# A change to a kernel

A Trainium2 kernel in raw Bass. Each change is traced through the code before it is run; then its result is given, and at the end why.

## The inputs

From the reference program:

~~~python
D_MODEL = 2048
BATCH = 1
SEQ = 256
DEPTH = 1
HEAD_DIM = 128
N_HEADS_FOX = 8
N_HEADS_MOBA = 8
WIDTH_FOX = N_HEADS_FOX * HEAD_DIM
WIDTH_MOBA = N_HEADS_MOBA * HEAD_DIM
FOX_Q_BLOCK = 128
MOBA_BLOCK = 256
MOBA_TOPK = 3
MOBA_Q_CHUNK = 16
D_FF = -(-(8 * D_MODEL) // (3 * 256)) * 256
ROPE_THETA = 10000.0
RMS_EPS = 1e-6
IN_COLS = 3 * WIDTH_FOX + 3 * WIDTH_MOBA + N_HEADS_FOX + 2 * D_MODEL
kernel_name = "hybrid_fox_moba_gated_swiglu"
_drawn_inputs = setup_inputs
def setup_inputs(seed: int = 0) -> dict:
    key = jax.random.key(seed)
    ks = jax.random.split(key, 12)
    f32 = jnp.float32
    def nrm(k, shape, fan_in):
        return jax.random.normal(k, shape, f32) * (fan_in ** -0.5)
    x = jax.random.normal(ks[0], (BATCH, SEQ, D_MODEL), f32)
    norm_mix = 1.0 + 0.02 * jax.random.normal(ks[1], (DEPTH, D_MODEL), f32)
    w_in = nrm(ks[2], (DEPTH, D_MODEL, IN_COLS), D_MODEL)
    b_forget = (jnp.linspace(1.0, 5.0, N_HEADS_FOX, dtype=f32)[None, :]
                + 0.1 * jax.random.normal(ks[3], (DEPTH, N_HEADS_FOX), f32))
    w_o_fox = nrm(ks[4], (DEPTH, WIDTH_FOX, D_MODEL), WIDTH_FOX)
    w_o_moba = nrm(ks[5], (DEPTH, WIDTH_MOBA, D_MODEL), WIDTH_MOBA)
    w_out = nrm(ks[6], (DEPTH, D_MODEL, D_MODEL), D_MODEL)
    norm_ffn = 1.0 + 0.02 * jax.random.normal(ks[7], (DEPTH, D_MODEL), f32)
    w_gate_up = nrm(ks[8], (DEPTH, D_MODEL, 2 * D_FF), D_MODEL)
    w_down = nrm(ks[9], (DEPTH, D_FF, D_MODEL), D_FF)
    norm_final = 1.0 + 0.02 * jax.random.normal(ks[10], (D_MODEL,), f32)
    return {"x": x, "norm_mix": norm_mix, "w_in": w_in, "b_forget": b_forget,
            "w_o_fox": w_o_fox, "w_o_moba": w_o_moba, "w_out": w_out,
            "norm_ffn": norm_ffn, "w_gate_up": w_gate_up, "w_down": w_down,
            "norm_final": norm_final}
def setup_inputs(seed=0):
    import zlib
    import numpy as np
    out = dict(_drawn_inputs(seed))
    spreads = {}
    factors = {'norm_mix': 7.118, 'norm_ffn': 3.903, 'norm_final': 2.864}
    for name, (base, spread) in spreads.items():
        noise = np.random.default_rng([zlib.crc32(name.encode()), seed]).standard_normal(out[name].shape)
        drawn = base * np.exp(spread * noise) if base else spread * noise
        out[name] = __import__('jax').numpy.asarray(drawn.astype(out[name].dtype))
    for name, factor in factors.items():
        out[name] = (out[name] * factor).astype(out[name].dtype)
    return out
~~~

## The kernel

This version passes the check below. Parts that the changes do not touch are left out, as marked.

~~~python
from contextlib import ExitStack
import concourse.bass as bass
from concourse import mybir
F32 = mybir.dt.float32
F32R = mybir.dt.float32r
ALU = mybir.AluOpType
ACT = mybir.ActivationFunctionType
AX = mybir.AxisListType
P = 128
TOKENS = 256
TT = TOKENS // P
D = 2048
HEAD = 128
HEADS = 8
WIDTH = HEADS * HEAD
D_FF = 5632
EPS = 1e-6
SCALE = float(HEAD) ** -0.5
MASKED = -1e30
COLS = 512
CHUNK_KT = 2
RING = 4
KT = D // P
FF_KT = D_FF // P
BLOCK_KT = COLS // P
IN_STEPS = KT // CHUNK_KT
O_STEPS = HEADS // CHUNK_KT
FF_STEPS = FF_KT // CHUNK_KT
GROUP_HEADS = COLS // HEAD
HALVES = HEADS // GROUP_HEADS
OUT_GROUPS = D // COLS
FF_GROUPS = D_FF // COLS
K_G, Q_G, V_G, GATE0_G, GATE1_G = range(5)
# ... lines 34 to 38 left out
C_FF = C_OUT + OUT_GROUPS * IN_STEPS
C_DOWN = C_FF + FF_GROUPS * 2 * IN_STEPS
CHUNKS = C_DOWN + OUT_GROUPS * FF_STEPS
PAIR_G = {K_G: (2, 1, 0), Q_G: (1, 2, 1), V_G: (0, 2, 1), GATE0_G: (1, 2, 2), GATE1_G: (0, 2, 2)}
PAIRS = (1, 0)
U_MERGE = 2 * PASSES + 1
# ... lines 45 to 50 stand in the diff
        self.number = i * per + base
        self.slot = base % RING
        self.use = i * (per // RING) + base // RING
        self.early = isinstance(self.number, int) and self.number < RING
def columns(i, start=0):
    return bass.ds(i * COLS + start, COLS)
def build(nc, x, norm_mix, w_in, b_forget, w_o_fox, w_o_moba, w_out, norm_ffn, w_gate_up, w_down,
          norm_final, rope_cos, rope_sin, out):
    x_rows = x.rearrange("b (t p) n -> p (b t) n", p=P)
    out_rows = out.rearrange("b (t p) n -> p (b t) n", p=P)
# ... lines 61 to 64 left out
    F_COL = 3 * WIDTH * 2
    GATE_COL = F_COL + HEADS
    with ExitStack() as ctx:
        sem = lambda name: ctx.enter_context(nc.semaphore(name))
        psum = lambda name, shape: ctx.enter_context(nc.psum_tensor(name, shape, F32))
        base = (nc.sbuf_base + 63) // 64 * 64
        at = [base]
        def place(name, shape, dtype=F32, offset=None):
            size = 4
            for n in shape[1:]:
                size *= n
            size = (size + 31) // 32 * 32
            if offset is None:
                offset = at[0]
                at[0] += size
            t = nc.alloc_sbuf_tensor_at(name, shape, dtype, offset=offset)
            return t, offset + size
        weight_raw, _ = place("weight_raw", [P, RING, CHUNK_KT, COLS])
        weight_high, _ = place("weight_high", [P, RING, CHUNK_KT, COLS], F32R)
        weight_low, _ = place("weight_low", [P, RING, CHUNK_KT, COLS], F32R)
        rows, _ = place("rows", [P, TT, D])
        second = at[0]
        o_high, _ = place("o_high", [P, 2 * HEADS, TOKENS], F32R)
        o_low, _ = place("o_low", [P, 2 * HEADS, TOKENS], F32R)
        x2_high, end = place("x2_high", [P, KT, TOKENS], F32R, offset=second)
        x2_low, end = place("x2_low", [P, KT, TOKENS], F32R, offset=end)
        scaled_rows, end = place("scaled_rows", [P, TT, D], offset=second)
        first = at[0]
        x_high, _ = place("x_high", [P, KT, TOKENS], F32R)
        x_low, _ = place("x_low", [P, KT, TOKENS], F32R)
        y_high, end = place("y_high", [P, KT, TOKENS], F32R, offset=first)
        y_low, end = place("y_low", [P, KT, TOKENS], F32R, offset=end)
        gates, _ = place("gates", [P, 2, TT, D])
        k_rows, _ = place("k_rows", [P, TT, COLS])
        q_rows, _ = place("q_rows", [P, TT, COLS])
        v_high, _ = place("v_high", [P, TT, COLS], F32R)
        v_low, _ = place("v_low", [P, TT, COLS], F32R)
        rope_a, _ = place("rope_a", [P, TT, COLS])
        rope_b, _ = place("rope_b", [P, TT, COLS])
        qk_high, _ = place("qk_high", [P, 2, TOKENS], F32R)
        qk_low, _ = place("qk_low", [P, 2, TOKENS], F32R)
        logits, _ = place("logits", [P, 3 * P])
        probs, _ = place("probs", [P, 3 * P])
        p_high, _ = place("p_high", [P, 3 * P], F32R)
        p_low, _ = place("p_low", [P, 3 * P], F32R)
        h_high, end = place("h_high", [P, FF_KT, TOKENS], F32R, offset=first)
        h_low, end = place("h_low", [P, FF_KT, TOKENS], F32R, offset=end)
        merge_a, end = place("merge_a", [P, TT, COLS], offset=end)
        merge_b, end = place("merge_b", [P, TT, COLS], offset=end)
        at[0] = max(at[0], end)
        identity, _ = place("identity", [P, P])
        causal, _ = place("causal", [P, 3 * P])
        up_to, _ = place("up_to", [P, 2 * P], F32R)
        gain_rows, _ = place("gain_rows", [KT, 2, P])
        gains, _ = place("gains", [P, 2, KT])
        w_forget, _ = place("w_forget", [P, KT, HEADS])
        w_forget_high, _ = place("w_forget_high", [P, KT, HEADS], F32R)
        w_forget_low, _ = place("w_forget_low", [P, KT, HEADS], F32R)
# ... lines 123 to 137 stand in the diff
        row_sum, _ = place("row_sum", [P, TT])
        row_sum_inv, _ = place("row_sum_inv", [P, TT])
        ones, _ = place("ones", [P, 2 * P])
        merge = (merge_a, merge_b)
        merge_y, silu, hidden_rows = k_rows, merge_a, merge_b
        final_gain, _ = place("final_gain", [P, D], offset=second + 4 * TT * D)
        acc = [psum(f"acc{n}", [P, TT, COLS]) for n in range(2)]
        turn2 = psum("turn2", [P, 2, COLS])
# ... lines 146 to 152 stand in the diff
        x_landed = [sem(f"x_landed{n}") for n in range(OUT_GROUPS)]
        stored = sem("stored")
        raw_landed = [sem(f"raw_landed{n}") for n in range(RING)]
        raw_free = sem("raw_free")
        high_ready = sem("high_ready")
        chunk_used = sem("chunk_used")
        evacuated = [sem(f"evacuated{n}") for n in range(3)]
        zeroed, consts = sem("zeroed"), sem("consts")
# ... lines 161 to 167 stand in the diff
        forget_vec, forget_act = sem("forget_vec"), sem("forget_act")
        decay_rounded, decay_split = sem("decay_rounded"), sem("decay_split")
        decay_summed, decay_ready = sem("decay_summed"), sem("decay_ready")
        rope_vec = sem("rope_vec")
        qk_in_psum, qk_rounded, qk_split = sem("qk_in_psum"), sem("qk_rounded"), sem("qk_split")
        v_rounded = sem("v_rounded")
        scores_in_psum, scores_masked = sem("scores_in_psum"), sem("scores_masked")
        row_max_ready, exp_done = sem("row_max_ready"), sem("exp_done")
        row_sum_inverted, probs_ready = sem("row_sum_inverted"), sem("probs_ready")
        p_in_psum, p_rounded, p_split = sem("p_in_psum"), sem("p_rounded"), sem("p_split")
        o_in_psum, o_rounded, o_split = sem("o_in_psum"), sem("o_rounded"), sem("o_split")
# ... lines 179 to 185 stand in the diff
        def pair_use(g, it):
            pair, per, n = PAIR_G[g]
            return pair, it * per + n
        block = ctx.enter_context(nc.Block())
        @block.sync
        def _(sp):
            for b in range(OUT_GROUPS):
                piece = slice(b * COLS, (b + 1) * COLS)
# ... lines 194 to 216 left out
            with sp.Fori(1, FF_GROUPS + 1) as n_1:
                for c in range(2 * IN_STEPS):
                    load(Chunk(n_1 - 1, 2 * IN_STEPS, C_FF + c),
                         w_ff_c[c % IN_STEPS][:, :, columns(n_1, D_FF * (c // IN_STEPS) - COLS)])
            with sp.Fori(1, OUT_GROUPS // 2 + 1) as i_1:
# ... lines 222 to 235 stand in the diff
            pool.wait_ge(zeroed, 3)
            pool.affine_select(out=identity[:, :], in_=identity[:, :], compare_op=ALU.not_equal, fill=1.0,
                               base=0, pattern=[[-1, P]], channel_multiplier=1).then_inc(consts, 1)
            for n in (0, 2):
                own = causal[:, n * P:(n + 1) * P]
                pool.affine_select(out=own, in_=own, compare_op=ALU.is_ge, fill=MASKED,
# ... lines 242 to 252 stand in the diff
            act.dma_start(bias_forget[:, :], b_forget.broadcast_to([P, HEADS])).then_inc(small_landed, 16)
# ... lines 254 to 261 stand in the diff
                    act.wait_ge(chunk_used, chunk.number - RING + 1)
                act.activation(weight_high[:, chunk.slot, :, :], weight_raw[:, chunk.slot, :, :], ACT.Copy)\
                   .then_inc(high_ready, 1)
            def round_block(dst, kt, scales, number):
                act.wait_ge(block_turned, number + 1)
                if scales is None:
                    act.activation(dst[:, bass.ds(kt, BLOCK_KT), :],
                                   turn[:, :, :].rearrange("p a (j n) -> p (a j) n", n=TOKENS), ACT.Copy)\
                       .then_inc(block_rounded, 1)
                    return
                for j in range(BLOCK_KT):
# ... lines 273 to 303 stand in the diff
            act.activation(forget[:, 4, :, :], forget[:, 3, :, :], ACT.Ln, bias=1.0).then_inc(forget_act, 1)
            act.wait_ge(rstd_ready, 1)
            def take_out(dst, g, it, half, branch, scales):
                pair, use = pair_use(g, it)
                act.wait_ge(chunk_used, Chunk(half, HALF_STEPS, HALVES * branch * HALF_STEPS
                                              + (g + 1) * IN_STEPS - 1).number + 1)
                for t in range(TT):
                    last = act.activation(dst[:, t, :], acc[pair][:, t, :], ACT.Copy, scale=scales[:, t:t + 1])
                last.then_inc(v_rounded if g == V_G else evacuated[pair], 1)
            def take_out_gate(g, it, half, branch):
                pair, _ = pair_use(g, it)
                act.wait_ge(chunk_used, Chunk(half, HALF_STEPS, HALVES * branch * HALF_STEPS
                                              + (g + 1) * IN_STEPS - 1).number + 1)
                for t in range(TT):
                    last = act.activation(gates[:, branch, t, bass.ds(half * 2 * COLS + COLS * (g - GATE0_G), COLS)],
                                          acc[pair][:, t, :], ACT.Copy, scale=rstd[:, 0, t:t + 1])
                last.then_inc(evacuated[pair], 1)
            for branch in range(2):
                with act.Fori(0, HALVES) as half:
                    it = half + HALVES * branch
                    for s in range(HALF_STEPS):
                        if branch == 0 and s == IN_STEPS - 1:
# ... lines 326 to 335 stand in the diff
                            if at_step == VALUES:
                                act.wait_ge(o_in_psum, head + 1)
                                act.activation(o_high[:, bass.ds(head, 1), :],
                                               ps_o[:, 0:TOKENS].unsqueeze(1), ACT.Copy).then_inc(o_rounded, 1)
# ... lines 340 to 343 left out
                            if at_step == SCORES:
# ... lines 345 to 347 left out
                                act.activation(probs[:, P:3 * P], logits[:, P:3 * P], ACT.Exp,
                                               bias=row_max_neg[:, 1:2], accum_out=row_sum[:, 1:2])\
                                   .then_inc(exp_done, 1)
# ... lines 351 to 356 stand in the diff
            def merge_steps(n, first):
                for s in range(2 * O_STEPS):
# ... lines 359 to 364 left out
                    if s == 2 and not first:
                        round_block(y_high, (n - 1) * BLOCK_KT, None, n + B_MERGE - 1)
                    round_chunk(Chunk(n, 2 * O_STEPS, C_MERGE + s + RING))
# ... lines 368 to 383 stand in the diff
                        if n == 0:
                            round_block(y_high, (OUT_GROUPS - 1) * BLOCK_KT, None, B_OUT - 1)
# ... lines 386 to 392 stand in the diff
                    if s == 0 and first:
                        root(1)
# ... lines 395 to 399 left out
                    if s == IN_STEPS - 1:
                        if first:
                            act.wait_ge(rstd_ready, 2)
                        act.wait_ge(chunk_used, Chunk(n, 2 * IN_STEPS, C_FF + s).number + 1)
                        for t in range(TT):
                            last = act.activation(silu[:, t, :], acc[PAIRS[0]][:, t, :], ACT.Silu,
                                                  scale=rstd[:, 1, t:t + 1])
                        last.then_inc(evacuated[PAIRS[0]], 1)
                    round_chunk(Chunk(n, 2 * IN_STEPS, C_FF + s + RING))
# ... lines 409 to 430 stand in the diff
                dve.wait_ge(high_ready, chunk.number + 1)
                dve.tensor_tensor(weight_low[:, chunk.slot, :, :], weight_raw[:, chunk.slot, :, :],
                                  weight_high[:, chunk.slot, :, :].bitcast(F32), ALU.subtract)\
                   .then_inc(raw_free, 1)
            def rest_of_block(high, low, kt, scales, number):
                dve.wait_ge(block_rounded, number + 1)
                if scales is None:
                    dve.tensor_tensor(low[:, bass.ds(kt, BLOCK_KT), :],
                                      turn[:, :, :].rearrange("p a (j n) -> p (a j) n", n=TOKENS),
                                      high[:, bass.ds(kt, BLOCK_KT), :].bitcast(F32), ALU.subtract)\
                       .then_inc(block_split, 1)
                    return
                for j in range(BLOCK_KT):
                    last = dve.scalar_tensor_tensor(
                        out=low[:, kt + j, :], in0=turn[:, j // 2, (j % 2) * TOKENS:(j % 2 + 1) * TOKENS],
# ... lines 446 to 456 stand in the diff
                dve.wait_ge(norm_act, n + 1)
                dve.reciprocal(y0, root_v).then_inc(norm_vec, 1)
                dve.wait_ge(norm_vec, 4 * n + 2)
                dve.tensor_tensor(t1, y0, y0, ALU.mult).then_inc(norm_vec, 1)
                dve.wait_ge(norm_vec, 4 * n + 3)
# ... lines 462 to 491 stand in the diff
                dve.scalar_tensor_tensor(out=forget[:, 0, t, :], in0=ps_forget[:, t, :], scalar=rstd[:, 0, t:t + 1],
                                         in1=bias_forget[:, :], op0=ALU.mult, op1=ALU.add)\
                   .then_inc((forget_vec, evacuated[0])[t], 1)
            dve.wait_ge(forget_vec, 1)
            dve.wait_ge(evacuated[0], 1)
            dve.tensor_scalar(forget[:, 2, :, :], forget[:, 0, :, :], -1.0, None, ALU.mult).then_inc(forget_vec, 1)
# ... lines 498 to 503 stand in the diff
                                     in1=forget[:, 4, :, :].rearrange("p t h -> p (t h)"),
                                     op0=ALU.max, op1=ALU.add).then_inc(forget_vec, 1)
            for kq in range(2):
                for t in range(TT):
                    for cs in range(2):
                        scale = rstd[:, 0, t:t + 1] if kq == 0 else rstd_q[:, t:t + 1]
# ... lines 510 to 513 left out
            def rotate(dst, g, it, half, branch, kq, turn_no):
                pair, use = pair_use(g, it)
# ... lines 516 to 522 left out
                done = half * 6 + 8 + 3 * turn_no
# ... lines 524 to 528 left out
            for branch in range(2):
                with dve.Fori(0, HALVES) as half:
                    it = half + HALVES * branch
                    for s in range(HALF_STEPS):
# ... lines 533 to 538 left out
                        if branch == 0 and s == IN_STEPS + 1:
                            dve.wait_ge(decay_summed, it + 1)
# ... lines 541 to 543 left out
                            dve.wait_ge(decay_ready, it + 1)
                        if branch == 1 and s == IN_STEPS - 1:
# ... lines 546 to 559 stand in the diff
                            if at_step == VALUES:
                                dve.wait_ge(o_rounded, head + 1)
# ... lines 562 to 588 left out
                            if at_step == SCORES + 1:
                                dve.wait_ge(exp_done, head + 1)
                                dve.reciprocal(row_sum_inv[:, :], row_sum[:, :]).then_inc(row_sum_inverted, 1)
                                dve.wait_ge(row_sum_inverted, head + 1)
# ... lines 593 to 598 stand in the diff
                    if s == 2 and not first:
                        rest_of_block(y_high, y_low, (n - 1) * BLOCK_KT, None, n + B_MERGE - 1)
                    for branch, dst in enumerate(merge):
                        if s == (branch + 1) * O_STEPS - 1:
                            pair = PAIRS[branch]
                            dve.wait_ge(chunk_used, Chunk(n, 2 * O_STEPS, C_MERGE + s).number + 1)
# ... lines 605 to 607 left out
                    if s == 2 * O_STEPS - 1:
                        for pair in PAIRS:
                            dve.wait_ge(evacuated[pair], n + U_MERGE + 1)
                        dve.tensor_tensor(merge_y[:, :, :], merge[0][:, :, :], merge[1][:, :, :], ALU.add)\
                           .then_inc(merged, 1)
                    rest_of_chunk(Chunk(n, 2 * O_STEPS, C_MERGE + s + RING))
# ... lines 614 to 628 stand in the diff
                        if n == 0:
                            rest_of_block(y_high, y_low, (OUT_GROUPS - 1) * BLOCK_KT, None, B_OUT - 1)
# ... lines 631 to 635 left out
            def ff_steps(n, first):
                for s in range(2 * IN_STEPS):
# ... lines 638 to 644 left out
                    if s == 2 * IN_STEPS - 1:
# ... lines 646 to 651 left out
                        last.then_inc(evacuated[PAIRS[1]], 1)
                    rest_of_chunk(Chunk(n, 2 * IN_STEPS, C_FF + s + RING))
# ... lines 654 to 665 stand in the diff
                                          rows[:, :, n * COLS:(n + 1) * COLS], gain, ALU.mult)\
# ... lines 667 to 683 stand in the diff
                        o = acc[pair][:, t, :]
# ... lines 685 to 715 stand in the diff
                pe.wait_ge(evacuated[2], it + 1)
                n = GROUP_HEADS
# ... lines 718 to 825 left out
            def ff_steps(n, first):
                for s in range(2 * IN_STEPS):
                    which, c = divmod(s, IN_STEPS)
# ... lines 829 to 839 left out
                    if c == 0:
                        pe.wait_ge(evacuated[pair], n + U_FF)
                    if s == IN_STEPS - BLOCK_KT // CHUNK_KT and first:
                        pe.wait_ge(block_split, B_FF)
                    multiply(Chunk(n, 2 * IN_STEPS, C_FF + s), x2_high, x2_low, c * CHUNK_KT, pair,
                             c == 0, c == IN_STEPS - 1)
# ... lines 846 to 864 stand in the diff
    import numpy as np
    import concourse.bacc as bacc
    from concourse.bass_utils import run_bass_kernel_spmd
    half = HEAD // 2
# ... lines 869 to 879 left out
~~~

## The check

Each version is built for the chip and then run in the instruction-level simulator with its race detector on. The run must end, and the outputs must be finite and agree with the reference within bounds. A version can fail by a data race, a semaphore race, a deadlock, NaN or inf, wrong values, a read of memory that it has not written, or a refusal by the build. The simulator fills memory that was never written with NaN and refuses most reads of bytes that still belong to an earlier tile.

## Change 1, to the kernel above

~~~diff
--- before.py
+++ after.py
@@ -45,6 +45,7 @@
 U_OUT = U_MERGE + OUT_GROUPS
 U_FF = U_OUT + OUT_GROUPS // 2
 U_DOWN = U_FF + FF_GROUPS
+ACT_RESULT, DVE_RESULT = (0, 3 * D // 8), ((3 * D // 8, 5 * D // 8), (5 * D // 8, D))
 B_MERGE, B_OUT, B_FF = 0, OUT_GROUPS, 2 * OUT_GROUPS
 class Chunk:
     def __init__(self, i, per, base):
@@ -123,15 +124,16 @@
         bias_forget, _ = place("bias_forget", [P, HEADS])
         rope, _ = place("rope", [P, 2, TT, HEAD // 2])
         rope_kq, _ = place("rope_kq", [P, 2, 2, TT, HEAD // 2])
+        forget_turned, _ = place("forget_turned", [HEADS, TOKENS])
         forget, _ = place("forget", [P, 5, TT, HEADS])
         decay_rows, _ = place("decay_rows", [P, TT, HEADS])
         decay_high, _ = place("decay_high", [P, TT, GROUP_HEADS], F32R)
         decay_low, _ = place("decay_low", [P, TT, GROUP_HEADS], F32R)
         decay_sum, _ = place("decay_sum", [P, TT, GROUP_HEADS])
-        squares, _ = place("squares", [P, 3, TT, OUT_GROUPS])
-        mean_square, _ = place("mean_square", [P, 3, TT])
-        norm_tmp, _ = place("norm_tmp", [P, 3, 6, TT])
-        rstd, _ = place("rstd", [P, 3, TT])
+        squares, _ = place("squares", [P, 4, TT, OUT_GROUPS])
+        mean_square, _ = place("mean_square", [P, 4, TT])
+        norm_tmp, _ = place("norm_tmp", [P, 4, 6, TT])
+        rstd, _ = place("rstd", [P, 4, TT])
         eps, _ = place("eps", [P, 1])
         rstd_q, _ = place("rstd_q", [P, TT])
         row_max_neg, _ = place("row_max_neg", [P, TT])
@@ -146,7 +148,8 @@
         acc.append(turn2)
         turn = psum("turn", [P, 2, COLS])
         ps_qk, ps_scores, ps_probs, ps_o = turn[:, 0, :], turn[:, 1, :], turn2[:, 0, :], turn2[:, 1, :]
-        ps_forget = acc[0][:, 0, 0:TT * HEADS].rearrange("p (t h) -> p t h", t=TT)
+        ps_forget_turned = acc[0][0:HEADS, 0, 0:TOKENS]
+        ps_forget = acc[0][:, 1, 0:TT * HEADS].rearrange("p (t h) -> p t h", t=TT)
         ps_gain = acc[1][:, 1, 0:2 * KT].rearrange("p (g k) -> p g k", g=2)
         small_landed, wf_landed, gain_landed, fin_landed = map(
             sem, ("small_landed", "wf_landed", "gain_landed", "fin_landed"))
@@ -161,7 +164,9 @@
         gains_turned = sem("gains_turned")
         x_turned, x_rounded, x_split = sem("x_turned"), sem("x_rounded"), sem("x_split")
         wf_rounded, wf_split = sem("wf_rounded"), sem("wf_split")
-        forget_logits = sem("forget_logits")
+        forget_multiplied, forget_taken, forget_logits = map(
+            sem, ("forget_multiplied", "forget_taken", "forget_logits"))
+        eps_ready = sem("eps_ready")
         squares_ready = sem("squares_ready")
         norm_vec, norm_act = sem("norm_vec"), sem("norm_act")
         squares_summed, rstd_ready, rstd_q_ready = sem("squares_summed"), sem("rstd_ready"), sem("rstd_q_ready")
@@ -179,7 +184,7 @@
         gate_ready = sem("gate_ready")
         merged = sem("merged")
         block_turned, block_rounded, block_split = sem("block_turned"), sem("block_rounded"), sem("block_split")
-        rows_added, final_scaled = sem("rows_added"), sem("final_scaled")
+        tile_done, rows_added, final_scaled = sem("tile_done"), sem("rows_added"), sem("final_scaled")
         result_act, result_dve = sem("result_act"), sem("result_dve")
         def split_count(chunk):
             return chunk.number + RING + 1
@@ -222,14 +227,15 @@
                 for c in range(2 * FF_STEPS):
                     load(Chunk(i_1 - 1, 2 * FF_STEPS, C_DOWN + c),
                          w_down_c[c % FF_STEPS][:, :, bass.ds(i_1 * (2 * COLS) + COLS * (c // FF_STEPS - 2), COLS)])
-            for ready, count, (t, part) in ((result_dve, 1, (1, 0)), (result_act, 1, (0, 0)),
-                                            (result_dve, 2, (1, 1)), (result_dve, 3, (0, 1))):
-                cols = slice(part * D // 2, (part + 1) * D // 2)
-                sp.wait_ge(ready, count)
-                sp.dma_start(out_rows[:, t, cols], scaled_rows[:, t, cols]).then_inc(stored, 16)
-            sp.wait_ge(stored, 16 * 2 * TT)
+            for t in range(TT):
+                for ready, count, (a, b) in ((result_dve, 2 * t + 1, DVE_RESULT[0]), (result_act, t + 1, ACT_RESULT),
+                                             (result_dve, 2 * t + 2, DVE_RESULT[1])):
+                    sp.wait_ge(ready, count)
+                    sp.dma_start(out_rows[:, t, a:b], scaled_rows[:, t, a:b]).then_inc(stored, 16)
+            sp.wait_ge(stored, 16 * 3 * TT)
         @block.gpsimd
         def _(pool):
+            pool.memset(eps[:, :], EPS).then_inc(eps_ready, 1)
             pool.memset(identity[:, :], 0.0).then_inc(zeroed, 1)
             pool.memset(causal[:, :], 0.0).then_inc(zeroed, 1)
             pool.memset(ones[:, 0:2 * P], 1.0).then_inc(zeroed, 1)
@@ -242,11 +248,12 @@
                                    base=0, pattern=[[-1, P]], channel_multiplier=1).then_inc(consts, 1)
             pool.affine_select(out=ones[:, 0:P], in_=ones[:, 0:P], compare_op=ALU.is_ge, fill=0.0,
                                base=0, pattern=[[1, P]], channel_multiplier=-1).then_inc(consts, 1)
-            pool.memset(eps[:, :], EPS).then_inc(consts, 1)
-            pool.wait_ge(consts, 5)
+            pool.wait_ge(consts, 4)
             pool.tensor_copy(up_to[:, :], ones[:, 0:2 * P]).then_inc(consts, 1)
         @block.scalar
         def _(act):
+            act.dma_start(w_forget[:, :, :], w_in.rearrange("l (k p) n -> p (l k) n", p=P)[:, :, F_COL:GATE_COL])\
+               .then_inc(wf_landed, 16)
             for n, g in enumerate((norm_mix, norm_ffn)):
                 act.dma_start(gain_rows[:, n, :], g.rearrange("l (k p) -> (l k) p", p=P))\
                    .then_inc(gain_landed, 16)
@@ -254,8 +261,6 @@
             for n, table in enumerate((rope_cos, rope_sin)):
                 act.dma_start(rope[:, n, :, :], table.rearrange("(t p) d -> p t d", p=P))\
                    .then_inc(small_landed, 16)
-            act.dma_start(w_forget[:, :, :], w_in.rearrange("l (k p) n -> p (l k) n", p=P)[:, :, F_COL:GATE_COL])\
-               .then_inc(wf_landed, 16)
             def round_chunk(chunk):
                 act.wait_ge(raw_landed[chunk.slot], chunk.use * 16 + 16)
                 if not chunk.early:
@@ -273,31 +278,44 @@
                     last = act.activation(dst[:, kt + j, :], turn[:, j // 2, (j % 2) * TOKENS:(j % 2 + 1) * TOKENS],
                                           ACT.Copy, scale=scales[:, kt + j:kt + j + 1])
                 last.then_inc(block_rounded, 1)
-            def root(n):
+            def root(n, t=slice(0, TT)):
                 act.wait_ge(squares_summed, n + 1)
-                act.activation(norm_tmp[:, n, 0, :], norm_tmp[:, n, 5, :], ACT.Sqrt, scale=1.0 / D,
+                act.activation(norm_tmp[:, n, 0, t], norm_tmp[:, n, 5, t], ACT.Sqrt, scale=1.0 / D,
                                bias=eps[:, 0:1]).then_inc(norm_act, 1)
             def load_root_table():
                 act.activation(norm_tmp[:, 0, 4, 0:1], eps[:, 0:1], ACT.Sqrt)
-            act.wait_ge(consts, 6)
+            def square_piece(b):
+                act.wait_ge(x_landed[b], 16)
+                for t in range(TT):
+                    piece = slice(b * COLS, (b + 1) * COLS)
+                    last = act.activation(gates[:, 0, t, piece], rows[:, t, piece], ACT.Square,
+                                          accum_out=squares[:, 0, t, b:b + 1])
+                if b == OUT_GROUPS - 1:
+                    last.then_inc(squares_ready, 1)
+            act.wait_ge(eps_ready, 1)
             load_root_table()
+            act.wait_ge(wf_landed, 16)
+            act.activation(w_forget_high[:, :, :], w_forget[:, :, :], ACT.Copy).then_inc(wf_rounded, 1)
+            square_piece(0)
             act.wait_ge(evacuated[1], 1)
             for b in range(KT // BLOCK_KT):
                 act.wait_ge(x_turned, b + 1)
                 pair = (turn, turn2)[b % 2]
                 for j in range(BLOCK_KT):
                     kt = b * BLOCK_KT + j
-                    last = act.activation(x_high[:, kt, :], pair[:, j // 2, (j % 2) * TOKENS:(j % 2 + 1) * TOKENS],
-                                          ACT.Copy, scale=gains[:, 0, kt:kt + 1])
-                last.then_inc(x_rounded, 1)
-            act.wait_ge(wf_landed, 16)
-            act.activation(w_forget_high[:, :, :], w_forget[:, :, :], ACT.Copy).then_inc(wf_rounded, 1)
-            for c in range(RING):
-                round_chunk(Chunk(0, RING, c))
-            for t in range(TT):
-                last = act.activation(gates[:, 0, t, :], rows[:, t, :], ACT.Square, accum_out=squares[:, 0, t, 0:1])
-            last.then_inc(squares_ready, 1)
+                    act.activation(x_high[:, kt, :], pair[:, j // 2, (j % 2) * TOKENS:(j % 2 + 1) * TOKENS],
+                                   ACT.Copy, scale=gains[:, 0, kt:kt + 1]).then_inc(x_rounded, 1)
+                if b == 1:
+                    square_piece(1)
+            round_chunk(Chunk(0, RING, 0))
+            act.wait_ge(forget_multiplied, 1)
+            act.activation(forget_turned[:, :], ps_forget_turned, ACT.Copy).then_inc(forget_taken, 1)
+            round_chunk(Chunk(0, RING, 1))
+            square_piece(2)
+            square_piece(3)
             root(0)
+            round_chunk(Chunk(0, RING, 2))
+            round_chunk(Chunk(0, RING, 3))
             act.wait_ge(forget_vec, 3)
             act.activation(forget[:, 3, :, :], forget[:, 1, :, :], ACT.Exp, scale=-1.0).then_inc(forget_act, 1)
             act.wait_ge(forget_act, 1)
@@ -326,10 +344,6 @@
                             take_out(k_rows, K_G, it, half, branch, rstd[:, 0, :])
                         if branch == 0 and s == 2 * IN_STEPS - 1:
                             take_out(q_rows, Q_G, it, half, branch, rstd_q)
-                        if s == 3 * IN_STEPS - 1:
-                            take_out(v_high, V_G, it, half, branch, rstd[:, 0, :])
-                        if s == 4 * IN_STEPS - 1:
-                            take_out_gate(GATE0_G, it, half, branch)
                         for h in range(GROUP_HEADS):
                             head = it * GROUP_HEADS + h
                             at_step = s - HEAD_STEPS * h
@@ -351,6 +365,10 @@
                             if at_step == TURN_P:
                                 act.wait_ge(p_in_psum, head + 1)
                                 act.activation(p_high[:, :], ps_probs[:, 0:3 * P], ACT.Copy).then_inc(p_rounded, 1)
+                        if s == 3 * IN_STEPS - 1:
+                            take_out(v_high, V_G, it, half, branch, rstd[:, 0, :])
+                        if s == 4 * IN_STEPS - 1:
+                            take_out_gate(GATE0_G, it, half, branch)
                         if s == HALF_STEPS - 1:
                             take_out_gate(GATE1_G, it, half, branch)
                         round_chunk(Chunk(half, HALF_STEPS, HALVES * branch * HALF_STEPS + s + RING))
@@ -368,16 +386,9 @@
             merge_steps(0, True)
             with act.Fori(1, OUT_GROUPS) as n:
                 merge_steps(n, False)
-            def sum_squares(norm, n, use, by_tile=False):
-                for t in range(TT):
-                    if by_tile and t == 0:
-                        act.wait_ge(rows_added, 1)
-                    else:
-                        act.wait_ge(evacuated[PAIRS[n % 2]], use + n // 2 + 1)
-                    last = act.activation(merge_a[:, t, :], rows[:, t, n * COLS:(n + 1) * COLS], ACT.Square,
-                                          accum_out=squares[:, norm, t, n:n + 1])
-                if n == OUT_GROUPS - 1:
-                    last.then_inc(squares_ready, 1)
+            def sum_squares(sums, t, n):
+                return act.activation(merge_a[:, t, :], rows[:, t, n * COLS:(n + 1) * COLS], ACT.Square,
+                                      accum_out=sums[:, t, n:n + 1])
             for n in range(OUT_GROUPS):
                 for s in range(IN_STEPS):
                     if s == 2:
@@ -386,7 +397,11 @@
                         else:
                             round_block(x2_high, (n - 1) * BLOCK_KT, gains[:, 1, :], B_OUT + n - 1)
                     if s == IN_STEPS - 1:
-                        sum_squares(1, n, U_OUT)
+                        act.wait_ge(evacuated[PAIRS[n % 2]], U_OUT + n // 2 + 1)
+                        for t in range(TT):
+                            last = sum_squares(squares[:, 1, :, :], t, n)
+                        if n == OUT_GROUPS - 1:
+                            last.then_inc(squares_ready, 1)
                     round_chunk(Chunk(n, IN_STEPS, C_OUT + s + RING))
             def ff_steps(n, first):
                 for s in range(2 * IN_STEPS):
@@ -409,22 +424,28 @@
             ff_steps(0, True)
             with act.Fori(1, FF_GROUPS) as n:
                 ff_steps(n, False)
-            round_block(h_high, (FF_GROUPS - 1) * BLOCK_KT, None, B_FF + FF_GROUPS - 1)
             act.wait_ge(chunk_used, C_DOWN)
             act.dma_start(final_gain[:, :], norm_final.rearrange("(a n) -> a n", a=1).broadcast_to([P, D]))\
                .then_inc(fin_landed, 16)
             load_root_table()
             for n in range(OUT_GROUPS):
                 for s in range(FF_STEPS):
-                    if s == FF_STEPS - 1:
-                        sum_squares(2, n, U_DOWN, by_tile=n == OUT_GROUPS - 1)
+                    if n == 0 and s == 2:
+                        round_block(h_high, (FF_GROUPS - 1) * BLOCK_KT, None, B_FF + FF_GROUPS - 1)
+                    if s == FF_STEPS - 1 and n < OUT_GROUPS - 1:
+                        act.wait_ge(evacuated[PAIRS[n % 2]], U_DOWN + n // 2 + 1)
+                        for t in range(TT):
+                            sum_squares(squares[:, 2 + t, :, :], t, n)
                     if C_DOWN + n * FF_STEPS + s + RING < CHUNKS:
                         round_chunk(Chunk(0, RING, C_DOWN + n * FF_STEPS + s + RING))
-            root(2)
-            act.wait_ge(rstd_ready, 3)
-            act.wait_ge(final_scaled, OUT_GROUPS)
-            act.activation(scaled_rows[:, 0, 0:D // 2], scaled_rows[:, 0, 0:D // 2], ACT.Copy,
-                           scale=rstd[:, 2, 0:1]).then_inc(result_act, 1)
+            for t in range(TT):
+                act.wait_ge(rows_added, t + 1)
+                sum_squares(squares[:, 2 + t, :, :], t, OUT_GROUPS - 1).then_inc(squares_ready, 1)
+                root(2 + t, slice(t, t + 1))
+                act.wait_ge(rstd_ready, 3 + t)
+                act.wait_ge(final_scaled, OUT_GROUPS + t)
+                piece = scaled_rows[:, t, slice(*ACT_RESULT)]
+                act.activation(piece, piece, ACT.Copy, scale=rstd[:, 2 + t, t:t + 1]).then_inc(result_act, 1)
         @block.vector
         def _(dve):
             def rest_of_chunk(chunk):
@@ -446,11 +467,11 @@
                         scalar=scales[:, kt + j:kt + j + 1], in1=high[:, kt + j, :].bitcast(F32),
                         op0=ALU.mult, op1=ALU.subtract)
                 last.then_inc(block_split, 1)
-            def root(n):
-                v, root_v, total = mean_square[:, n, :], norm_tmp[:, n, 0, :], norm_tmp[:, n, 5, :]
-                y0, t1, t2 = (norm_tmp[:, n, 1 + k, :] for k in range(3))
+            def root(n, t=slice(0, TT)):
+                v, root_v, total = mean_square[:, n, t], norm_tmp[:, n, 0, t], norm_tmp[:, n, 5, t]
+                y0, t1, t2 = (norm_tmp[:, n, 1 + k, t] for k in range(3))
                 dve.wait_ge(squares_ready, n + 1)
-                dve.tensor_reduce(total, squares[:, n, :, 0:OUT_GROUPS if n else 1], AX.X, ALU.add)\
+                dve.tensor_reduce(total, squares[:, n, t, :], AX.X, ALU.add)\
                    .then_inc(squares_summed, 1)
                 dve.wait_ge(squares_summed, n + 1)
                 dve.tensor_scalar(v, total, 1.0 / D, EPS, ALU.mult, ALU.add).then_inc(norm_vec, 1)
@@ -462,30 +483,28 @@
                 dve.scalar_tensor_tensor(out=t2, in0=v, scalar=-0.5, in1=t1, op0=ALU.mult, op1=ALU.mult)\
                    .then_inc(norm_vec, 1)
                 dve.wait_ge(norm_vec, 4 * n + 4)
-                dve.scalar_tensor_tensor(out=rstd[:, n, :], in0=t2, scalar=1.5, in1=y0, op0=ALU.add, op1=ALU.mult)\
+                dve.scalar_tensor_tensor(out=rstd[:, n, t], in0=t2, scalar=1.5, in1=y0, op0=ALU.add, op1=ALU.mult)\
                    .then_inc(rstd_ready, 1)
                 dve.wait_ge(rstd_ready, n + 1)
             dve.wait_ge(gains_turned, 1)
             dve.tensor_copy(gains[:, :, :], ps_gain).then_inc(evacuated[1], 1)
             dve.wait_ge(evacuated[1], 1)
-            for b in range(KT // BLOCK_KT):
-                dve.wait_ge(x_rounded, b + 1)
-                pair = (turn, turn2)[b % 2]
-                for j in range(BLOCK_KT):
-                    kt = b * BLOCK_KT + j
-                    last = dve.scalar_tensor_tensor(
-                        out=x_low[:, kt, :], in0=pair[:, j // 2, (j % 2) * TOKENS:(j % 2 + 1) * TOKENS],
-                        scalar=gains[:, 0, kt:kt + 1], in1=x_high[:, kt, :].bitcast(F32),
-                        op0=ALU.mult, op1=ALU.subtract)
-                last.then_inc(x_split, 1)
             dve.wait_ge(wf_rounded, 1)
             dve.tensor_tensor(w_forget_low[:, :, :], w_forget[:, :, :], w_forget_high[:, :, :].bitcast(F32),
                               ALU.subtract).then_inc(wf_split, 1)
-            for c in range(RING):
-                rest_of_chunk(Chunk(0, RING, c))
+            for kt in range(KT):
+                b, j = divmod(kt, BLOCK_KT)
+                dve.wait_ge(x_rounded, kt + 1)
+                dve.scalar_tensor_tensor(
+                    out=x_low[:, kt, :], in0=(turn, turn2)[b % 2][:, j // 2, (j % 2) * TOKENS:(j % 2 + 1) * TOKENS],
+                    scalar=gains[:, 0, kt:kt + 1], in1=x_high[:, kt, :].bitcast(F32),
+                    op0=ALU.mult, op1=ALU.subtract).then_inc(x_split, 1)
+            rest_of_chunk(Chunk(0, RING, 0))
+            rest_of_chunk(Chunk(0, RING, 1))
             root(0)
             dve.tensor_scalar(rstd_q[:, :], rstd[:, 0, :], SCALE, None, ALU.mult).then_inc(rstd_q_ready, 1)
             dve.wait_ge(rstd_q_ready, 1)
+            rest_of_chunk(Chunk(0, RING, 2))
             dve.wait_ge(forget_logits, 1)
             dve.wait_ge(small_landed, 48)
             for t in range(TT):
@@ -498,6 +517,7 @@
             dve.wait_ge(forget_vec, 2)
             dve.tensor_tensor(forget[:, 1, :, :], forget[:, 0, :, :], forget[:, 2, :, :], ALU.max)\
                .then_inc(forget_vec, 1)
+            rest_of_chunk(Chunk(0, RING, 3))
             dve.wait_ge(forget_act, 2)
             dve.scalar_tensor_tensor(out=decay_rows[:, :, :].rearrange("p t h -> p (t h)"),
                                      in0=forget[:, 2, :, :].rearrange("p t h -> p (t h)"), scalar=0.0,
@@ -546,14 +566,6 @@
                             rotate(k_rows, K_G, it, half, branch, 0, 0)
                         if branch == 1 and s == 2 * IN_STEPS - 1:
                             rotate(q_rows, Q_G, it, half, branch, 1, 1)
-                        if s == 3 * IN_STEPS - 1:
-                            pair, _ = pair_use(V_G, it)
-                            dve.wait_ge(v_rounded, it + 1)
-                            for t in range(TT):
-                                last = dve.scalar_tensor_tensor(
-                                    out=v_low[:, t, :], in0=acc[pair][:, t, :], scalar=rstd[:, 0, t:t + 1],
-                                    in1=v_high[:, t, :].bitcast(F32), op0=ALU.mult, op1=ALU.subtract)
-                            last.then_inc(evacuated[pair], 1)
                         for h in range(GROUP_HEADS):
                             head = it * GROUP_HEADS + h
                             at_step = s - HEAD_STEPS * h
@@ -593,6 +605,14 @@
                                 dve.tensor_scalar(probs[:, 0:P], probs[:, 0:P], row_sum_inv[:, 0:1], None, ALU.mult)
                                 dve.tensor_scalar(probs[:, P:3 * P], probs[:, P:3 * P], row_sum_inv[:, 1:2], None,
                                                   ALU.mult).then_inc(probs_ready, 1)
+                        if s == 3 * IN_STEPS - 1:
+                            pair, _ = pair_use(V_G, it)
+                            dve.wait_ge(v_rounded, it + 1)
+                            for t in range(TT):
+                                last = dve.scalar_tensor_tensor(
+                                    out=v_low[:, t, :], in0=acc[pair][:, t, :], scalar=rstd[:, 0, t:t + 1],
+                                    in1=v_high[:, t, :].bitcast(F32), op0=ALU.mult, op1=ALU.subtract)
+                            last.then_inc(evacuated[pair], 1)
                         rest_of_chunk(Chunk(half, HALF_STEPS, HALVES * branch * HALF_STEPS + s + RING))
             def merge_steps(n, first):
                 for s in range(2 * O_STEPS):
@@ -614,15 +634,10 @@
             merge_steps(0, True)
             with dve.Fori(1, OUT_GROUPS) as n:
                 merge_steps(n, False)
-            def add_residual(n, last_chunk, by_tile=False):
+            def add_residual(n, last_chunk):
                 pair, piece = acc[PAIRS[n % 2]], rows[:, :, n * COLS:(n + 1) * COLS]
                 dve.wait_ge(chunk_used, last_chunk + 1)
-                if by_tile:
-                    dve.tensor_tensor(piece[:, 0, :], pair[:, 0, :], piece[:, 0, :], ALU.add).then_inc(rows_added, 1)
-                    dve.tensor_tensor(piece[:, 1, :], pair[:, 1, :], piece[:, 1, :], ALU.add)\
-                       .then_inc(evacuated[PAIRS[n % 2]], 1)
-                else:
-                    dve.tensor_tensor(piece, pair[:, :, :], piece, ALU.add).then_inc(evacuated[PAIRS[n % 2]], 1)
+                dve.tensor_tensor(piece, pair[:, :, :], piece, ALU.add).then_inc(evacuated[PAIRS[n % 2]], 1)
             for n in range(OUT_GROUPS):
                 for s in range(IN_STEPS):
                     if s == 2:
@@ -654,12 +669,13 @@
             ff_steps(0, True)
             with dve.Fori(1, FF_GROUPS) as n:
                 ff_steps(n, False)
-            rest_of_block(h_high, h_low, (FF_GROUPS - 1) * BLOCK_KT, None, B_FF + FF_GROUPS - 1)
-            dve.wait_ge(fin_landed, 16)
             for n in range(OUT_GROUPS):
                 for s in range(FF_STEPS):
-                    if s == FF_STEPS - 1:
-                        add_residual(n, C_DOWN + (n + 1) * FF_STEPS - 1, by_tile=n == OUT_GROUPS - 1)
+                    if n == 0 and s == 2:
+                        rest_of_block(h_high, h_low, (FF_GROUPS - 1) * BLOCK_KT, None, B_FF + FF_GROUPS - 1)
+                        dve.wait_ge(fin_landed, 16)
+                    if s == FF_STEPS - 1 and n < OUT_GROUPS - 1:
+                        add_residual(n, C_DOWN + (n + 1) * FF_STEPS - 1)
                         dve.wait_ge(evacuated[PAIRS[n % 2]], U_DOWN + n // 2 + 1)
                         gain = final_gain[:, n * COLS:(n + 1) * COLS].unsqueeze(1).broadcast_to([P, TT, COLS])
                         dve.tensor_tensor(scaled_rows[:, :, n * COLS:(n + 1) * COLS],
@@ -667,17 +683,28 @@
                            .then_inc(final_scaled, 1)
                     if C_DOWN + n * FF_STEPS + s + RING < CHUNKS:
                         rest_of_chunk(Chunk(0, RING, C_DOWN + n * FF_STEPS + s + RING))
-            root(2)
-            dve.wait_ge(final_scaled, OUT_GROUPS)
-            for t, part in ((1, 0), (1, 1), (0, 1)):
-                piece = scaled_rows[:, t, part * D // 2:(part + 1) * D // 2]
-                dve.tensor_scalar(piece, piece, rstd[:, 2, t:t + 1], None, ALU.mult).then_inc(result_dve, 1)
+            cols = slice(D - COLS, D)
+            for t in range(TT):
+                if t == 0:
+                    dve.wait_ge(tile_done, 1)
+                else:
+                    dve.wait_ge(chunk_used, CHUNKS)
+                dve.tensor_tensor(rows[:, t, cols], acc[PAIRS[(OUT_GROUPS - 1) % 2]][:, t, :], rows[:, t, cols],
+                                  ALU.add).then_inc(rows_added, 1)
+                dve.wait_ge(rows_added, t + 1)
+                dve.tensor_tensor(scaled_rows[:, t, cols], rows[:, t, cols], final_gain[:, cols], ALU.mult)\
+                   .then_inc(final_scaled, 1)
+                root(2 + t, slice(t, t + 1))
+                dve.wait_ge(final_scaled, OUT_GROUPS + t)
+                for a, b in DVE_RESULT:
+                    piece = scaled_rows[:, t, a:b]
+                    dve.tensor_scalar(piece, piece, rstd[:, 2 + t, t:t + 1], None, ALU.mult).then_inc(result_dve, 1)
         @block.tensor
         def _(pe):
-            def multiply(chunk, high, low, kt, pair, first, last):
+            def multiply(chunk, high, low, kt, pair, first, last, tiles=range(TT), done=chunk_used):
                 pe.wait_ge(raw_free, split_count(chunk))
                 for k in range(CHUNK_KT):
-                    for t in range(TT):
+                    for t in tiles:
                         x_h = high[:, kt + k, t * P:(t + 1) * P]
                         x_l = low[:, kt + k, t * P:(t + 1) * P]
                         w_h, w_l = weight_high[:, chunk.slot, k, :], weight_low[:, chunk.slot, k, :]
@@ -685,31 +712,42 @@
                         pe.matmul(o, x_h, w_h, start=first and k == 0, stop=False)
                         pe.matmul(o, x_h, w_l, start=False, stop=False)
                         mm = pe.matmul(o, x_l, w_h, start=False, stop=last and k == CHUNK_KT - 1)
-                mm.then_inc(chunk_used, 1)
+                if done is not None:
+                    mm.then_inc(done, 1)
             def turn_block(src, pair, what=block_turned):
                 for j in range(BLOCK_KT):
                     for t in range(TT):
                         last = pe.transpose(pair[:, j // 2, (j % 2) * TOKENS + t * P:(j % 2) * TOKENS + (t + 1) * P],
                                             src[:, t, j * P:(j + 1) * P], identity[:, :])
                 last.then_inc(what, 1)
-            pe.wait_ge(consts, 6)
+            pe.wait_ge(consts, 5)
             pe.wait_ge(gain_landed, 32)
             for n in range(2):
                 last = pe.transpose(ps_gain[:, n, :], gain_rows[:, n, :], identity[0:KT, 0:KT])
             last.then_inc(gains_turned, 1)
+            def forget_block(b):
+                pe.wait_ge(x_split, (b + 1) * BLOCK_KT)
+                for kt in range(b * BLOCK_KT, (b + 1) * BLOCK_KT):
+                    for n, (w, xt) in enumerate(((w_forget_high, x_high), (w_forget_low, x_high),
+                                                 (w_forget_high, x_low))):
+                        last = pe.matmul(ps_forget_turned, w[:, kt, :], xt[:, kt, :], start=kt == 0 and n == 0,
+                                         stop=kt == KT - 1 and n == 2)
+                if b == KT // BLOCK_KT - 1:
+                    last.then_inc(forget_multiplied, 1)
             for b in range(KT // BLOCK_KT):
                 pe.wait_ge(x_landed[b], 16)
                 if b >= 2:
-                    pe.wait_ge(x_split, b - 1)
+                    pe.wait_ge(x_split, (b - 1) * BLOCK_KT)
                 turn_block(rows[:, :, b * COLS:(b + 1) * COLS], (turn, turn2)[b % 2], x_turned)
-            pe.wait_ge(x_split, KT // BLOCK_KT)
-            pe.wait_ge(wf_split, 1)
+                if b == 1:
+                    pe.wait_ge(wf_split, 1)
+                if b >= 1:
+                    forget_block(b - 1)
+            forget_block(KT // BLOCK_KT - 1)
+            pe.wait_ge(forget_taken, 1)
             for t in range(TT):
-                for kt in range(KT):
-                    x_h, x_l = x_high[:, kt, t * P:(t + 1) * P], x_low[:, kt, t * P:(t + 1) * P]
-                    pe.matmul(ps_forget[:, t, :], x_h, w_forget_high[:, kt, :], start=kt == 0, stop=False)
-                    pe.matmul(ps_forget[:, t, :], x_h, w_forget_low[:, kt, :], start=False, stop=False)
-                    last = pe.matmul(ps_forget[:, t, :], x_l, w_forget_high[:, kt, :], start=False, stop=kt == KT - 1)
+                last = pe.transpose(ps_forget[:, t, :], forget_turned[:, t * P:(t + 1) * P],
+                                    identity[0:HEADS, 0:HEADS])
             last.then_inc(forget_logits, 1)
             def sum_decay(it):
                 pe.wait_ge(decay_split, it + 1)
@@ -846,19 +884,23 @@
             ff_steps(0, True)
             with pe.Fori(1, FF_GROUPS) as n:
                 ff_steps(n, False)
-            pe.wait_ge(evacuated[PAIRS[1]], U_DOWN)
-            pe.wait_ge(block_split, B_FF + FF_GROUPS - 1)
-            turn_block(hidden_rows, turn)
-            with pe.Fori(0, OUT_GROUPS // 2) as i:
-                for s in range(2 * FF_STEPS):
-                    which, c = divmod(s, FF_STEPS)
-                    pair = PAIRS[which]
+            for n in range(OUT_GROUPS):
+                pair, chunk = PAIRS[n % 2], lambda c: Chunk(0, RING, C_DOWN + n * FF_STEPS + c)
+                whole = FF_STEPS - (RING if n == OUT_GROUPS - 1 else 0)
+                for c in range(whole):
+                    if n == 0 and c == 2:
+                        pe.wait_ge(evacuated[PAIRS[1]], U_DOWN)
+                        pe.wait_ge(block_split, B_FF + FF_GROUPS - 1)
+                        turn_block(hidden_rows, turn)
                     if c == 0:
-                        pe.wait_ge(evacuated[pair], i + U_DOWN)
-                    if s == FF_STEPS - BLOCK_KT // CHUNK_KT:
+                        pe.wait_ge(evacuated[pair], n // 2 + U_DOWN)
+                    if c == FF_STEPS - BLOCK_KT // CHUNK_KT:
                         pe.wait_ge(block_split, B_FF + FF_GROUPS)
-                    multiply(Chunk(i, 2 * FF_STEPS, C_DOWN + s), h_high, h_low, c * CHUNK_KT, pair,
-                             c == 0, c == FF_STEPS - 1)
+                    multiply(chunk(c), h_high, h_low, c * CHUNK_KT, pair, c == 0, c == FF_STEPS - 1)
+            for t in range(TT):
+                for c in range(whole, FF_STEPS):
+                    multiply(chunk(c), h_high, h_low, c * CHUNK_KT, pair, False, c == FF_STEPS - 1, (t,),
+                             chunk_used if t == TT - 1 else tile_done if c == FF_STEPS - 1 else None)
 _INS = ["x", "norm_mix", "w_in", "b_forget", "w_o_fox", "w_o_moba", "w_out", "norm_ffn", "w_gate_up", "w_down",
         "norm_final"]
 def kernel(**inputs):
~~~

### Trace

1. Hunks in order.
- `ACT_RESULT` = (0,768), `DVE_RESULT` = (768,1280),(1280,2048).
- New `forget_turned` [8,256]; `squares`, `mean_square`, `norm_tmp`, `rstd` grow to 4 slots.
- `ps_forget_turned` in `acc[0]` bank 0, partitions 0-7; `ps_forget` moves to bank 1.
- New semaphores `forget_multiplied`, `forget_taken`, `eps_ready`, `tile_done`.
- SP: six stores, `stored` 96.
- Pool: `eps` first, on `eps_ready`; `consts` ends at 5.
- ACT: `w_forget` DMA first; `root` takes `t`; `square_piece`; `x_rounded` per kt; forget copy; V and GATE0 evacuations move behind the head steps; `sum_squares` rewritten; last h block moves to n=0, s=2; tail per tile.
- DVE: `root` reduces four columns; `x_low` per kt on `x_split`; chunk splits spread out; `v_low` moves; tail per tile.
- PE: `multiply` takes `tiles`, `done`; `forget_block`; forget transposes; down loop unrolled, last four chunks per tile.

2. `consts`. Increments: identity 1, causal 2 and 3, ones 4. `pool.wait_ge(consts, 4)` precedes the `up_to` copy, which makes 5, and PE waits 5. ACT needs only `eps`, and waits `eps_ready`. The counts agree.

3. The `x_high`/`x_low` loop and PSUM banks. `turn` is [128,2,512] fp32, so `turn[:, a, :]` is one 2 KiB bank. The slice `pair[:, j // 2, (j % 2) * TOKENS:...]` puts j=0,1 in bank 0 and j=2,3 in bank 1.
Old code: ACT incremented with `last.then_inc(x_rounded, 1)` after all four copies, and DVE waited `x_rounded, b + 1`, so ACT had left the pair before DVE entered it.
New code: every copy has `.then_inc(x_rounded, 1)` and DVE waits `dve.wait_ge(x_rounded, kt + 1)`.
- kt=0: ACT reads `turn[:, 0, 0:256]`, `x_rounded`=1. DVE is released and reads `turn[:, 0, 0:256]`.
- ACT's next instruction is kt=1, which reads `turn[:, 0, 256:512]`: the same bank, all 128 partitions. The only wait on ACT in this loop is `x_turned, b + 1`, once per block, already met.
- Does anything hold ACT's kt=1 until DVE's kt=0 ends, or DVE's kt=0 until ACT's kt=1 ends? ACT never waits on `x_split`; DVE waits for count 1 only. DVE's earlier waits (`gains_turned`, `evacuated[1]`, `wf_rounded`) are all raised before ACT's kt=0.
- kt=1: DVE (bank 0) beside ACT kt=2 (bank 1) is clean. DVE kt=2 beside ACT kt=3 shares bank 1.
- Middle, b=2, kt=8/9: `turn` bank 0 again. Last, kt=14/15: `turn2` bank 1.
The Trainium skill, page "PSUM — Partial Sum Buffer", states that two engines on one bank and quadrant at once collide, a ScalarE read against a VectorE read included, even at disjoint columns. Eight pairs (DVE even kt, ACT kt+1) are unordered. This is a PSUM bank conflict.

4. Reuse of the pair by PE. b=2 waits `x_split, 4`; b=3 waits 8. `x_split`=4 means DVE finished kt 0-3, and each followed ACT's copy through `x_rounded`. The overwrite of `turn` is ordered.

5. Forget path. `forget_block(b)` waits `x_split` 4, 8, 12, 16; `wf_split` is waited at b=1 before the first call. The stationary operand is [128,8], the moving one [128,256], the output [8,256] in one bank, with `start` only at kt=0, n=0. The transposes between blocks write `turn`/`turn2`, other banks, so the written-bits of `acc[0]` bank 0 survive. ACT copies after `forget_multiplied`; PE waits `forget_taken`, then transposes [8,128] with an 8×8 identity to [128,8] in bank 1. DVE reads after `forget_logits`; `evacuated[0]` follows, so it also covers ACT's read of bank 0.

6. Prologue deadlock? ACT: `wf_landed`, `square_piece(0)` on a DMA, `evacuated[1]` from DVE after `gains_turned`. PE b=2 needs `x_split` 4, which needs ACT kt 0-3 only. `square_piece(1)` waits a DMA. `forget_multiplied` needs `x_split` 16, which DVE gives before `rest_of_chunk(0)`. DVE `root(0)` needs `squares_ready` 1, given by `square_piece(3)` before ACT's `root(0)`. DVE's chunk 2 needs ACT's `round_chunk(2)`, which follows ACT's `root(0)`, itself needing only `squares_summed` 1. DVE's chunk 3 precedes its `forget_act` wait and ACT's chunk 3 precedes its `forget_vec` wait. No cycle.

7. `squares` slot 0. All four columns are written for both t, so `squares[:, n, t, :]` reads nothing unwritten. Slots 2 and 3 are written only at [2,0] and [3,1] and read with `slice(t, t + 1)` at the same places. Pieces 0-2 carry no increment of their own; the reduce waits on piece 3's last instruction, on the same strict-FIFO queue.

8. Moved V, `v_low` and GATE0 evacuations. They now follow the head steps within the same s. `HEAD_STEPS`, `VALUES` and PE's head loop are left out, so a cycle there cannot be tested.

9. Down loop, FF_STEPS=22. PE at n=0, c=2 waits `evacuated[1], U_DOWN` and turns the block; ACT and DVE take it at s=2. By then they have split chunks up to C_DOWN+5, so PE's c=0,1 are free to run. kt 40-43 are first read at c=20, behind `block_split, B_FF + FF_GROUPS`. The `fin_landed` wait precedes the first use at s=21. ACT's `chunk_used, C_DOWN` wait stays before the `final_gain` DMA.

10. Tail. n=3: pair = `PAIRS[1]` = 0, whole = 18. Chunks 18-21 are the last four, so their slots are never refilled; they were split at s=14-17. t=0 increments `tile_done` at c=21 only; t=1 increments `chunk_used` four times, reaching `CHUNKS`. DVE reads `acc[0][:, 0, :]` (bank 0) after `tile_done` while PE writes bank 1: separate banks. Counts: `squares_ready` 1, 2, then 3 and 4 against waits n+1; `rstd_ready` 3+t; `final_scaled` 3 from the loop, then 4 and 5 against `OUT_GROUPS + t`; `result_dve` 1-4, `result_act` 1-2; stores 6×16=96. Column ranges tile 0-2048 without overlap. ACT's read of `rows` follows `rows_added`. The tail is consistent.

11. Space. `forget_turned` adds 1024 bytes and the four small tensors about 100.

12. Weighing. Steps 4-7 and 9-10 close on quoted waits; step 8 is open. Step 3 has no closing line: DVE's read at even kt and ACT's read at kt+1 share a PSUM bank with no semaphore between them, starting at kt=0/1 in the prologue, before any open place is reached. Both are reads, so the values may come out right if the detector counts only writes; that leaves some chance of a pass. The forecast is a PSUM bank conflict in `turn` bank 0.

Verdict before the run: it fails with a data race (chance of passing: 30 in 100).

### Result

The version failed with a data race.

~~~text
PsumBankConflict: PSUM bank conflict (core 0): DVE READ(turn) and the earlier Activation READ(turn) both use PSUM bank 6, partitions 0-31, and nothing orders them: the earlier instruction is Activation instruction #12 and engine DVE is only synchronized with Activation instructions through #11.
Prior Instruction I-1479 : ACT Activation out=[dt.float32r@x_high_58_set+256:[[4096, 128], [1, 256]]] in=[dt.float32@turn_set+256:[[1024, 128], [1, 256]], 0, dt.float32@gains_83_set+1:[[32, 128], [1, 1]], 0] func=ActivationFunctionType.Copy  update:S[x_rounded]++1
Current Instruction I-3005 : DVE TensorScalarPtr wait:S[x_rounded]>=1 out=[dt.float32r@x_low_59_set:[[4096, 128], [1, 256]]] in=[dt.float32@turn_set:[[1024, 128], [1, 256]], dt.float32@gains_83_set:[[32, 128], [1, 1]], dt.float32@x_high_58_set:[[4096, 128], [1, 256]]] op0=AluOpType.mult reverse0=False op1=AluOpType.subtract reverse1=False apply_transpose=False is_tensor_scalar_addr=False is_scalar_tensor_tensor=True is_tensor_tensor_scan=False negate_second_output=False  update:S[x_split]++1
~~~

## Trying a fix

Step 3 found this fault: DVE I-3005, released by `x_rounded` 1, reads `turn` bank 6 beside ACT I-1479's read at offset 256. DVE must wait until both copies of a bank are done; rounding its wait up to even keeps the per-slice increments.

~~~diff
--- before.py
+++ after.py
@@ -495,5 +495,5 @@
             for kt in range(KT):
                 b, j = divmod(kt, BLOCK_KT)
-                dve.wait_ge(x_rounded, kt + 1)
+                dve.wait_ge(x_rounded, kt // 2 * 2 + 2)
                 dve.scalar_tensor_tensor(
                     out=x_low[:, kt, :], in0=(turn, turn2)[b % 2][:, j // 2, (j % 2) * TOKENS:(j % 2 + 1) * TOKENS],
~~~

Slices 2m and 2m+1 share one bank, and DVE now enters it at count 2m+2, after both ACT copies. In this loop ACT returns to that bank only through `x_turned`, which PE raises after `x_split` 4 or 8. ACT makes copies 2m and 2m+1 with no wait between them, and the last wait is 16, the last count, so no deadlock arises in the printed prologue. The moved V and GATE0 evacuations rest on left-out head steps and remain the main risk. Chance of passing: 77 in 100.

The patched version passed the check.

The run confirms the repair in the simulator; it was not run on a chip. It cures the fault: DVE enters a bank only after both ACT copies from it. DVE's even slice no longer overlaps ACT's next copy, so the handoff is per bank, still finer than per block. The forecast's risk in the moved V and GATE0 evacuations rested on left-out head steps. That hunk passed only with the rest and is not proven alone.

## Why change 1 failed

The rule that decides comes from the Trainium skill, page "PSUM — Partial Sum Buffer": two engines may not access one bank and quadrant at once, read against read included, even at disjoint columns. In the kernel before the change, `last.then_inc(x_rounded, 1)` came after all four copies of a block, so DVE's wait covered both banks.

By the same page, a chip would be harmed when the reads overlap: `PSUM_COLLISION`, status 1004, and wrong read data (not run).

The trace in hindsight. Step 3 decided it.

False in step 3: "The only wait on ACT in this loop is `x_turned`"; `square_piece(1)` adds `act.wait_ge(x_landed[b], 16)` after b=1, which does not touch the pair. False in step 11: "about 100"; with `place` rounding to 32 bytes the growth is 32+0+32+0 = 64. False in step 9: "`evacuated[1], U_DOWN`" at c=2; `PAIRS[1]` is 0, so PE waits on `evacuated[0]` there, and on `evacuated[1]` at c=0, which does not touch the fault.

Step 12's doubt, "if the detector counts only writes", is settled: it flags two reads. Step 8 rested on left-out lines; the patched version keeps those moves, and the sizes of step 11, and passes in the simulator. The trace named no second fault.

To carry over. When a per-block semaphore between two engines that access the same PSUM tensor is refined to per-slice, map each slice to its 2 KiB bank and its quadrants. Check that each access of one engine to a bank and quadrant is ordered, in either direction, against every access of the other engine to them, reads included.
